# A change to a kernel

A Trainium2 kernel in raw Bass. Each change is traced through the code before it is run; then its result is given, and at the end why.

## The inputs

From the reference program:

~~~python
D_MODEL = 2048
BATCH = 1
SEQ = 256
DEPTH = 1
N_MIXERS = 2
HEAD_DIM = 128
GDN_QK_HEADS = D_MODEL // HEAD_DIM
GDN_V_HEADS = 2 * GDN_QK_HEADS
GDN_CONV = 4
GDN_CHUNK = 64
GDN_DQK = GDN_QK_HEADS * HEAD_DIM
GDN_DV = GDN_V_HEADS * HEAD_DIM
GDN_CONV_CH = 2 * GDN_DQK + GDN_DV
GDN_IN = GDN_CONV_CH + GDN_DV + 2 * GDN_V_HEADS
NSA_Q_HEADS = D_MODEL // HEAD_DIM
NSA_KV_HEADS = NSA_Q_HEADS // 4
NSA_GROUP = NSA_Q_HEADS // NSA_KV_HEADS
N_BRANCH = 3
CMP_LEN = 32
CMP_STRIDE = 16
SLC_LEN = 64
SLC_TOP = 16
WINDOW = 512
NSA_QBLOCK = 64
NSA_DQ = NSA_Q_HEADS * HEAD_DIM
NSA_DKV = NSA_KV_HEADS * HEAD_DIM
NSA_IN = NSA_DQ + 6 * NSA_DKV + NSA_Q_HEADS * N_BRANCH
_FF_RAW = -(-8 * D_MODEL // 3)
D_FF = -(-_FF_RAW // 256) * 256
ROPE_THETA = 10000.0
POS_OFFSET_MAX = 32768
LN_EPS = 1e-5
NORM_EPS = 1e-6
ALPHA_DN = (2 * DEPTH) ** 0.25
BETA_DN = (8 * DEPTH) ** -0.25
CHUNK = 64
CONV_WIDTH = D_MODEL
CONV_K = 3
SSM_WIDTH = D_MODEL // 2
SSM_GROUP = 16
SSM_STATE = 64
def setup_inputs(seed=0):
    out = dict(first_inputs(seed))
    for name, value in second_inputs(seed + 1).items():
        if name != "x":
            out[name + "_2"] = value
    return out
def setup_inputs(seed=0):
    import zlib
    import numpy as np
    out = dict(_drawn_inputs(seed))
    spreads = {}
    factors = {'mod_b': 4.884,
     'ln_b': 3.617,
     'gdn_norm_w': 3.353,
     'norm_g_2': 5.887,
     'a_re_2': 64.0,
     'a_im_2': 64.0,
     'log_dt_2': 64.0,
     'b_re_2': 64.0,
     'b_im_2': 64.0,
     'c_re_2': 64.0,
     'c_im_2': 64.0,
     'b_glu_2': 200.0,
     'final_g_2': 22.039,
     'd_skip_2': 4.817,
     'w_glu_2': 7.005,
     'w_out_b_2': 4.262}
    for name, (base, spread) in spreads.items():
        noise = np.random.default_rng([zlib.crc32(name.encode()), seed]).standard_normal(out[name].shape)
        drawn = base * np.exp(spread * noise) if base else spread * noise
        out[name] = __import__('jax').numpy.asarray(drawn.astype(out[name].dtype))
    for name, factor in factors.items():
        out[name] = (out[name] * factor).astype(out[name].dtype)
    return out
~~~

## The kernel

This version passes the check below. Parts that the changes do not touch are left out, as marked.

~~~python
import math
from contextlib import ExitStack
import concourse.bass as bass
import concourse.mybir as mybir
F32 = mybir.dt.float32
F32R = mybir.dt.float32r
ALU = mybir.AluOpType
ACT = mybir.ActivationFunctionType
P = 128
T = 256
TT = T // P
D = 2048
KD = D // P
NH = 32
NQK = 16
NIT = NQK // 2
VH = 4
GQ, GK, GV, GZ, GB, GA = 0, 2048, 4096, 8192, 12288, 12320
FF = 5632
KF = FF // P
PAIRS = 32
ALPHA = 2.0 ** 0.25
LN_EPS = 1e-5
EPS = 1e-6
LEVELS = (2, 4, 8, 16, 32)
BIG = -1.0e30
V_MODB, V_C, V_FG = 0, 96, 112
V_LNG, V_LNB, V_NG, V_CW2 = 128, 160, 192, 208
V_CW = 256
V_NW, V_BGLU, V_DSK = 512, 513, 521
V_ROWS = (128, 128, 128, 128, 17)
def order(*names):
    return {n: i + 1 for i, n in enumerate(names)}
PEO = order("ssq", "rows", "gram", "ktok", "vt1", *[f"{a}{s}" for s in LEVELS for a in ("x", "tx")],
            "u32", "x64", "ux64", "v0", "md0", "s", "o0", "r", "qs", "v1", "o1", "md1")
VO = order("qn", "qkn", "dt", "lt", "lm", "at", "us1", "tc",
           *[f"{a}{s}" for s in LEVELS for a in (("x", "t", "us") if s < 32 else ("x", "t"))],
           "x64", "u64", "md0", "o0", "rhs1", "o1", "oz", "md1", "on", "og")
AO = order("rnq", "rn", "exp", "kg", "vtok", "u1", "z", *[f"u{s}" for s in LEVELS], "v0", "s", "qs", "v1", "qkv", "rstd")
GO = order("rowm")
LN_QSCALE = -0.5 * math.log(128.0)
N_VEC = 12
NCH = 24
N_GDN = NCH * (NIT + 1)
RING = 3
PAUSE = (3, 4, 23)
PIECES = ((0, 2), (2, 4), (4, 8), (8, 12), (12, 16))
FIRST_PAUSE = (1, 4, 23)
LATE = NIT * 8 + 24
LATE_AT = {12: 3, 13: 4, 14: 5, 15: 6, 16: 7}
CK_FF = 40
CK_FB = CK_FF + 16
CK_FD = CK_FB + 24 * (KF // 4 - 1)
CK_HYB = CK_FD + 8
CK_MIX = CK_HYB + 32
CK_GA = CK_MIX + 128
CK_GLU = CK_GA + 8
CK_TAIL = CK_GLU + 8
CK_LAST = CK_TAIL + 3 * 28
CK_O = CK_LAST + 20
CK_END = CK_O + 32
AHEAD = 3
LAST_DOWN = ((0, 0), (0, 1), (1, 0), (1, 1), (0, 2), (1, 2), (0, 3), (1, 3))
W_GDN = 128 * (NIT + 1)
def out_chunk(t):
    if t < 8:
        return t // 2 % 2, 12 + 2 * (t // 4) + t % 2, t in (5, 7)
    return 2 + (t - 8) // 16, (t - 8) % 16, (t - 8) % 16 == 15
FIRST = [(g, 2 * c + i) for c in range(4) for g in range(3) for i in range(2)]
def chunk_of(g, n):
    return FIRST[n] if isinstance(g, int) and g == 0 else (n // 8, n % 8)
def gdn_bytes(g, n):
    return sum(32 if chunk_of(g, m)[0] == 0 else 16 for m in range(n % 4, n + 1, 4))
C_V, C_BG, C_CG, C_ZA, C_U, C_ZB, C_GA, C_GB = 0, 2048, 4096, 6144, 8192, 9216, 10240, 12288
MAGIC = 12582912.0
LN2_HI = 0.693359375
LN2_LO = math.log(2.0) - LN2_HI
TURN = (6.28125, 0.0019350051879882812, 2 * math.pi - 6.28125 - 0.0019350051879882812)
AO0 = 1
# ... lines 80 to 87 stand in the diff
        return [("mod", t) for t in range(a, b)]
    def chunk(n):
        return [("chunk", n)]
    def cols(s):
        return [("cols", s)]
    return [
        chunk(0) + mods(9, 11) + chunk(1) + mods(11, 12) + chunk(2) + cols(2) + chunk(3) + mods(12, 16)
        + chunk(4) + cols(3) + chunk(5) + mods(16, 18),
        chunk(6) + mods(18, 19) + chunk(7) + mods(19, 20) + chunk(8) + cols(4) + chunk(9) + mods(20, 24)
        + chunk(10) + cols(5) + chunk(11) + mods(24, 26),
        chunk(12) + mods(26, 28) + chunk(13) + cols(6) + chunk(14) + mods(28, 29) + chunk(15) + mods(29, 32) + cols(7)
        + chunk(16) + chunk(17),
        [("chunk", n) for n in range(18, NCH)],
    ]
def loads_order():
    def beside(first, until, *at):
        return [x for t in range(first, until) for x in [("mod", t)] + [("chunk", n) for n, m in at if m == t]]
    return [
        [("chunk", 0)] + beside(9, 18, (1, 9), (2, 10), (3, 11), (4, 14), (5, 15)),
        [("chunk", 6)] + beside(18, 26, (7, 18), (8, 19), (9, 19), (10, 22), (11, 23)),
        [("chunk", 12)] + beside(26, 32, (13, 26), (14, 27), (15, 28), (16, 31), (17, 31)),
        [("chunk", n) for n in range(18, NCH)],
    ]
OPENING = opening_order()
LOADS = loads_order()
def build(nc, A, out):
    ctx = ExitStack()
    with ctx:
        def sb(name, shape, dt=F32):
            return ctx.enter_context(nc.sbuf_tensor(name, shape, dt))
        def sem(name):
            return ctx.enter_context(nc.semaphore(name))
        ident = sb("ident", [P, P])
        ones = sb("ones", [P, P])
        mneg = sb("mneg", [P, P])
        m1t = sb("m1t", [P, P])
        masks = sb("masks", [P, 6, P])
        msk = {s: masks[:, i, :] for i, s in enumerate(LEVELS)}
        vc = sb("vc", [P, 640])
        cwv = vc[:, V_CW:V_CW + 256].rearrange("p (a t) -> p a t", a=4)
        identc = masks[:, 5, 0:64]
        pick4 = masks[:, 5, 64:64 + NH]
        modt = sb("modt", [P, 96])
        cst = sb("cst", [P, 4])
        sc1p = sb("sc1p", [P, KD])
        condt = sb("condt", [P, KD])
        x_at = nc.sbuf_base
        xT = sb("xT", [P, KD, T])
        h_at = nc.sbuf_base
        sb("hT", [P, KD, T])
        wr_at = nc.sbuf_base
        wr = sb("wr", [P, 10, 1024])
        ARENA = 31900
        arena_at = nc.sbuf_base
        arena = sb("arena", [P, ARENA])
        at = [0]
        def take(*shape):
            n = 1
            for s in shape:
                n *= s
            v = arena[:, at[0]:at[0] + n]
            at[0] += n
            assert at[0] <= ARENA, at
            names = "abcd"[:len(shape)]
            return v.rearrange(f"p ({' '.join(names)}) -> p {' '.join(names)}",
                               **{k: s for k, s in zip(names[:-1], shape[:-1])}) if len(shape) > 1 else v
        oT = take(NH, T)
        xtok = oT[:, 0:16, :].rearrange("p a b -> p (a b)").rearrange("p (t n) -> p t n", t=TT)
        vstage = oT[:, 16:19, :].rearrange("p a b -> p (a b)")[:, 0:640].rearrange("p (t n) -> p t n", t=5)
        mw = [take(4, 512) for _ in range(2)]
        acc = take(2, 512)
        mod_at = [at[0] + 2048 * i for i in range(3)]
        late_at = at[0]
        pend = take(8, T)
        zpend = take(VH, T)
        qk = take(4, T)
        vT = take(VH, T)
        zt = take(8, P)
        Xb = take(8, P)
        tb_at = at[0]
# ... lines 168 to 180 left out
        vtok = take(8, P)
# ... lines 182 to 355 left out
        s_pe = sem("s_pe")
        s_v = sem("s_v")
        s_a = sem("s_a")
# ... lines 359 to 363 left out
        s_vv, s_aa, s_gg = sem("s_vv"), sem("s_aa"), sem("s_gg")
# ... lines 365 to 439 left out
            def link(ins):
                n[0] += 1
                ins.then_inc(own, 1)
                eng.wait_ge(own, n[0])
# ... lines 444 to 459 left out
        def _(sp):
# ... lines 461 to 465 left out
            def gdn_load(g, c):
                sp.wait_ge(s_low, g * NCH + (c + 1))
                grp, kp = chunk_of(g, c)
                dst, k = wraw[c % 4], slice(2 * kp, 2 * kp + 2)
                if grp == 0:
                    sp.dma_start(dst[:, :, 0:256], w_in[:, k, bass.ds(g * 256 + GQ, 256)]).then_inc(s_w[c % 4], 16)
                    sp.dma_start(dst[:, :, 256:512], w_in[:, k, bass.ds(g * 256 + GK, 256)]).then_inc(s_w[c % 4], 16)
                else:
                    sp.dma_start(dst, w_in[:, k, bass.ds(g * 512 + (GV if grp == 1 else GZ), 512)]).then_inc(s_w[c % 4], 16)
# ... lines 475 to 484 left out
            with sp.Fori(0, NIT - 1) as j:
                for c in range(NCH):
                    gdn_load(j + 1, c)
            for c in range(NCH):
                sp.wait_ge(s_low, NIT * NCH + (c + 1))
# ... lines 490 to 495 left out
            def load(j, per, c, src):
# ... lines 497 to 499 left out
                sp.dma_start(wraw[c % 4], src).then_inc(s_w[c % 4], 16)
            def loads(j, per, c, w, first, n, cols=0):
                for t in range(n):
                    src = w[:, 2 * t:2 * t + 2, first:]
                    load(j, per, c + t, src[:, :, bass.ds(cols, 512)])
# ... lines 505 to 508 left out
            for half in range(2):
                for g in range(2):
                    loads(0, 0, 4 * half + 2 * g, w_out[:, 24 + 4 * half:28 + 4 * half, :], 512 * g, 2)
# ... lines 512 to 543 left out
            for i, (t, half) in enumerate(((0, 0), (0, 1), (1, 1))):
                sp.wait_ge(s_fin, i + 1)
                cols = slice(1024 * half, 1024 * half + 1024)
# ... lines 547 to 549 left out
        def _(pool):
            link, restart = chain(pool, s_gg)
            def mod_load(base, t):
                pool.wait_ge(s_acc, base + (t - 1))
                k = t % 4
                pool.dma_start(mw[t % 2], mod_w[:, 4 * k:4 * k + 4, bass.ds(base * 128 + (t // 4) * 512, 512)])\
                    .then_inc(s_mw[t % 2], 16)
            def late_load(i):
                k = 2 * i
                pool.dma_start(late[i], mod_w[:, k:k + 2, LATE * 128 + 512:LATE * 128 + 1024]).then_inc(s_lw[i], 16)
# ... lines 560 to 564 left out
            nc.gpsimd.affine_select(out=ident[:], in_=ident[:], compare_op=ALU.not_equal, fill=1.0, base=0,
# ... lines 566 to 574 left out
            nc.gpsimd.affine_select(out=mneg[:], in_=mneg[:], compare_op=ALU.is_ge, fill=BIG, base=0,
                                    pattern=[[1, P]], channel_multiplier=-1).then_inc(s_cst, 1)
            for s, m in [(1, m1t)] + list(msk.items()):
                link(nc.gpsimd.memset(m[:], 0.0))
                nb = P // (2 * s)
                half = m[:].rearrange("p (b two s) -> p b two s", two=2, s=s)
                v = half[:, :, 1, :] if s == 1 else half[:, :, 0, :]
                lo, hi = (0, 0) if s == 1 else (s, 2 * s - 1)
                link(nc.gpsimd.memset(v, 1.0))
                link(nc.gpsimd.affine_select(out=v, in_=v, compare_op=ALU.is_ge, fill=0.0, base=-lo,
                                             pattern=[[-2 * s, nb], [0, s]], channel_multiplier=1))
                nc.gpsimd.affine_select(out=v, in_=v, compare_op=ALU.is_ge, fill=0.0, base=hi,
                                        pattern=[[2 * s, nb], [0, s]], channel_multiplier=-1).then_inc(s_cst, 1)
            def batch(it, last=False):
# ... lines 589 to 592 left out
                for t in range(1, 22):
# ... lines 594 to 596 left out
                    if last:
                        if t in (7, 11):
                            mod_load(LATE, 2 + (t - 7) // 4)
                        if t in (12, 14, 16):
                            if t == 12:
                                pool.wait_ge(s_a, (NIT - 1) * len(AO) + AO0 + AO["u2"])
# ... lines 603 to 619 left out
            with pool.Fori(0, NIT - 1) as j:
                batch(j)
            batch(NIT - 1, True)
            restart()
            pool.wait_ge(s_v, NIT * len(VO))
# ... lines 625 to 662 left out
            def row_load(dst, src, sem):
                pool.dma_start(dst, src.unsqueeze(0).broadcast_to([P, D])).then_inc(sem, 16)
# ... lines 665 to 726 left out
        def _(pe):
            def tr(dst, src):
                n = src.shape[0]
                return nc.tensor.transpose(dst, src, ident[0:n, 0:n])
# ... lines 731 to 751 left out
            for t, n in enumerate(V_ROWS):
                dst = pd[0][:, 512 + t * P:512 + t * P + n] if t < 4 else pd[1][:, 512:512 + n]
                m = tr(dst, vstage[0:n, t, :])
# ... lines 755 to 812 left out
            def ochunk(c):
                if c == 12:
                    pe.wait_ge(s_cd, NIT * 2)
                pe.wait_ge(s_low, NIT * NCH + (c + 5))
# ... lines 817 to 819 left out
                for h in range(TT):
                    if c == 0:
                        pe.wait_ge(s_zo, 2 * NIT - 1 + h)
# ... lines 823 to 859 left out
            def delta(it):
                bp, bv, ba, bg = it * len(PEO), it * len(VO), it * len(AO), it * len(GO)
                def V(name): pe.wait_ge(s_v, bv + VO[name])
                def Ac(name): pe.wait_ge(s_a, ba + AO0 + AO[name])
# ... lines 864 to 899 left out
                def block(bank, half, i):
                    col = 512 * (i // 4) + 64 * (i % 4)
                    return bank[64 * half:64 * half + 64, col:col + 64]
# ... lines 903 to 930 left out
                for s in LEVELS:
                    V(f"x{s}")
                    Ac(f"u{s // 2}")
                    if s == 2:
                        Ac("vtok")
                    for b, n in each_block():
                        half, i = crossed(b, n)
                        r = slice(64 * half, 64 * half + 64)
# ... lines 939 to 968 left out
                for h in range(VH):
                    m = nc.tensor.matmul(pd[0][:, h * P:(h + 1) * P], Ub[:, h, :], vtok[:, h, :], start=True, stop=True)
# ... lines 971 to 1004 left out
                m.then_inc(s_pe, 1 if it < NIT - 1 else 2)
                if it < NIT - 1:
# ... lines 1007 to 1025 left out
            for j in range(1, NIT - 1):
                steps = beside(delta(j), steps, lambda c: gchunk(j + 1, c))
            steps = beside(delta(NIT - 1), steps, ochunk)
# ... lines 1029 to 1082 left out
            for t in range(CK_FF - 1):
# ... lines 1084 to 1096 left out
                if t == 2:
                    pe.wait_ge(s_v, NIT * len(VO))
# ... lines 1099 to 1118 left out
                if t == 22:
                    pe.wait_ge(s_acc, LATE + 8)
# ... lines 1121 to 1132 left out
            def flip(n, p, src, bank):
                pe.wait_ge(s_xn, 5 * n + p + 1)
                for k in range(*PIECES[p]):
                    for h in range(TT):
                        m = tr(bank[:, k % 4 * T + h * P:k % 4 * T + (h + 1) * P], src[:, h, k * P:(k + 1) * P])
# ... lines 1138 to 1145 left out
            def normed(n, t, src, bank):
                if t == 2:
                    pe.wait_ge(s_ap, 9)
                    flip(n, 3, src, bank)
                if t == 4:
                    pe.wait_ge(s_hx, 5 * n + 2)
                    flip(n, 4, src, pd[0])
# ... lines 1153 to 1235 left out
            def flip_tokens(src):
                for k in range(4):
                    for h in range(TT):
                        m = tr(pg[1][:, k * T + h * P:k * T + (h + 1) * P], halves(fl(src))[:, h, k * P:(k + 1) * P])
# ... lines 1240 to 1316 left out
        def _(act):
# ... lines 1318 to 1320 left out
            with nc.allow_non_contiguous_dma("small vectors"):
                rows = []
                def vrow(col, src):
                    n = src.shape[0]
                    tile, r = col // P, col % P
                    assert r + n <= P
                    rows.append((vstage[r:r + n, tile, :], src))
# ... lines 1328 to 1342 left out
                for dst, src in rows:
                    act.dma_start(dst, src).then_inc(s_vec, 16)
# ... lines 1345 to 1407 left out
            def z_out(g, half):
                first_g = isinstance(g, int) and g == 0
                if half == 0 and not first_g:
# ... lines 1411 to 1413 left out
                cut = slice(512 * half, 512 * half + 512)
# ... lines 1415 to 1419 left out
            def silu_v(g):
                act.wait_ge(s_cd, g * 2 + 2)
                a(vT.rearrange("p a b -> p (a b)"), pend[:, 4:8, :].rearrange("p a b -> p (a b)"), ACT.Silu).then_inc(s_a, 1)
            def silu_z(g):
                act.wait_ge(s_zo, 2 * g + 2)
                a(zt.rearrange("p a b -> p (a b)"), zpend.rearrange("p a b -> p (a b)"), ACT.Silu).then_inc(s_a, 1)
            def delta(it, more):
# ... lines 1427 to 1437 left out
                a(pd[0][:, 0:512], pd[0][:, 0:512], ACT.Exp, scale=-0.5, bias=cst[:, 2:3]).then_inc(s_a, 1)
                a(pd[0][:, 512:1024], pd[0][:, 512:1024], ACT.Exp, scale=-0.5).then_inc(s_a, 1)
# ... lines 1440 to 1445 left out
                a(dTb.rearrange("p a b -> p (a b)"), dTb.rearrange("p a b -> p (a b)"), ACT.Exp).then_inc(s_a, 1)
# ... lines 1447 to 1450 left out
                a(vtok[:, 0:VH, :].rearrange("p a b -> p (a b)"), pd[0][:, 512:1024], ACT.Copy).then_inc(s_a, 1)
                yield
                PEw("vt1")
                a(vtok[:, VH:8, :].rearrange("p (a b) t -> p a (b t)", a=2),
                  pd[0][:].rearrange("p (a c) -> p a c", a=2)[:, :, 256:512], ACT.Copy).then_inc(s_a, 1)
                def cross(s):
                    V(f"us{s}")
                    a(Uc[0:64, 0:4, :], heads(Us)[64:P, :, 0, :], ACT.Copy)
                    a(Uc[64:P, 0:4, :], heads(Us)[0:64, :, 1, :], ACT.Copy).then_inc(s_a, 1)
# ... lines 1460 to 1463 left out
                for s in LEVELS:
                    if s < 32:
                        cross(s)
                    else:
# ... lines 1468 to 1471 left out
                        a(Uc[0:64, 0:4, :], pd[0][0:64, 512:768].rearrange("p (n t) -> p n t", t=64), ACT.Copy)\
                            .then_inc(s_a, 1)
# ... lines 1474 to 1477 left out
                m.then_inc(s_a, 1)
                yield
                PEw("s")
                a(Sb.rearrange("p a b -> p (a b)"), pd[1][:, 0:512], ACT.Copy).then_inc(s_a, 1)
# ... lines 1482 to 1485 left out
                m.then_inc(s_a, 1)
# ... lines 1487 to 1492 left out
                m.then_inc(s_a, 1)
# ... lines 1494 to 1496 left out
                else:
                    act.wait_ge(s_a, it * len(AO) + AO0 + AO["v1"])
                    act.sem_inc(s_a, 1)
# ... lines 1500 to 1509 left out
                a(rstd, rstd, ACT.Exp, scale=-0.5).then_inc(s_a, 1)
# ... lines 1511 to 1531 left out
            def beside(j, taps=True):
                steps = delta(j, taps)
                for t in range(1, 24):
# ... lines 1535 to 1547 left out
                    if isinstance(j, int) and j == NIT - 2 and t in OUT_EARLY:
# ... lines 1549 to 1572 left out
            with act.Fori(0, NIT - 2) as j:
                beside(j)
                turn(j)
            beside(NIT - 2)
            turn(NIT - 2)
            beside(NIT - 1, False)
            act.wait_ge(s_pk, N_GDN + 3)
            high(0, 0, 2)
            act.wait_ge(s_v, (NIT - 1) * len(VO) + VO["og"])
# ... lines 1582 to 1689 left out
            def gelu():
                act.wait_ge(s_yt, 10)
                a(fl(yb), fl(yb), ACT.Gelu_apprx_tanh).then_inc(s_gel, 1)
            def out_ga(j, per, c):
                used(j, per, c)
                if not isinstance(j, int):
                    act.wait_ge(s_m, j + 2)
                a(fl(gat), pg[0][:], ACT.Sigmoid).then_inc(s_gate, 1)
            def out_gb(j, per, c, n):
                used(j, per, c)
                act.wait_ge(s_ms, n + 1)
                a(fl(gbt), pd[1][:], ACT.Sigmoid).then_inc(s_gb, 1)
            def out_glu(i):
                used(0, 0, CK_GLU + 4 * i + 3)
                for n in range(4):
                    k = 4 * i + n
                    m = a(glu[:, k, :], (pd[1], pg[1])[i][:, n * T:(n + 1) * T], ACT.Sigmoid,
                          bias=vc[:, V_BGLU + k:V_BGLU + k + 1])
                m.then_inc(s_glu, 1)
            def ya_high(c):
                act.wait_ge(s_yg, 2)
                a(fl(ya_s[0][:, 4 * c:4 * c + 4, :]), fl(yaT[:, 4 * c:4 * c + 4, :]), ACT.Copy).then_inc(s_yah, 1)
            stream(0, 0, CK_GA, 8, {0: gelu, 7: lambda: out_ga(0, 0, CK_GA + 7)})
            stream(0, 0, CK_GLU, 8, {3: lambda: out_glu(0), 7: lambda: out_glu(1)})
            stream(0, 0, CK_TAIL, 28, {**{t: (lambda t=t: ya_high(t)) for t in range(4)},
                                       7: lambda: out_gb(0, 0, CK_TAIL + 7, 0),
                                       27: lambda: (act.wait_ge(s_m, 2), out_ga(0, 0, CK_TAIL + 27))})
            with act.Fori(1, 3) as j:
                stream(j, 28, CK_TAIL, 28, {7: lambda: out_gb(j, 28, CK_TAIL + 7, j),
                                            27: lambda: out_ga(j, 28, CK_TAIL + 27)})
            stream(0, 0, CK_LAST, 20, {7: lambda: out_gb(0, 0, CK_LAST + 7, 3)})
            nc.scalar.preload_act_table_set("natural_log_exp_and_others")
            def squares_o(g):
                act.wait_ge(s_x3, g + 1)
                for t in range(TT):
                    link(a(sqo, res[:, t, 512 * g:512 * (g + 1)], ACT.Square, accum_out=ssq2[:, t, g:g + 1]))
                act.sem_inc(s_sq, 1)
                for t in range(TT):
                    link(a(ssq1[:, t:t + 1], ssq2[:, t, g:g + 1], ACT.Identity, scale=1.0 / D,
                           bias=ssq1[:, t:t + 1] if g else cst[:, 0:1]))
            def inverse_o(t):
                act.wait_ge(s_x3, 4 + t)
                link(a(sqo, res[:, t, 1536:2048], ACT.Square, accum_out=ssq2[:, t, 3:4]))
                link(a(rs[:, t:t + 1], ssq2[:, t, 3:4], ACT.Ln, scale=1.0 / D, bias=ssq1[:, t:t + 1]))
                a(rs[:, t:t + 1], rs[:, t:t + 1], ACT.Exp, scale=-0.5).then_inc(s_rs, 1)
            restart()
            stream(0, 0, CK_O, 32, {8 * g + 12: (lambda g=g: squares_o(g)) for g in range(3)})
            for t in range(TT):
                inverse_o(t)
            act.wait_ge(s_rs, 8)
            act.wait_ge(s_fg, 3)
            a(res[:, 1, 0:1024], res[:, 1, 0:1024], ACT.Copy, scale=rs[:, 1:2]).then_inc(s_fa, 1)
            act.wait_ge(s_fa, 1)
            act.dma_start(out[0, P:T, 0:1024], res[:, 1, 0:1024]).then_inc(s_out, 16)
        @block.vector
        def _(dve):
            v = nc.vector
            link, restart = chain(dve, s_vv)
            stt = v.scalar_tensor_tensor
            def mod_column(s):
                dve.wait_ge(s_cs, s + 1)
                i = 4 * MOD_SEQ[s]
                v.tensor_tensor(modt[:, i:i + 4], pd[0][:, 0:4], vc[:, V_MODB + i:V_MODB + i + 4], ALU.add)\
                    .then_inc(s_mc, 1)
            def hidden_first(c):
                dve.wait_ge(s_mc, 2 * c + 2)
                v.tensor_scalar(sc1p[:, 4 * c:4 * c + 4], modt[:, KD + 4 * c:KD + 4 * c + 4], 1.0, None, ALU.add)\
                    .then_inc(s_mt, 1)
                dve.wait_ge(s_mt, c + 1)
                if c == 0:
                    dve.wait_ge(s_a0, A0["x3"])
                for k in range(4 * c, 4 * c + 4):
                    m = v.tensor_scalar(xT[:, k, :], xT[:, k, :], sc1p[:, k:k + 1], modt[:, k:k + 1], ALU.mult, ALU.add)
                m.then_inc(s_h1, 1)
            def hidden_low(c):
                dve.wait_ge(s_h2, c + 1)
                x4, h4, l4 = (b[:, 4 * c:4 * c + 4, :].rearrange("p a b -> p (a b)") for b in (xT, h_s[0], h_s[1]))
                v.tensor_tensor(l4, x4, h4.bitcast(F32), ALU.subtract).then_inc(s_h3, 1)
            def first_low(n):
                dve.wait_ge(s_hi, n + 1)
# ... lines 1770 to 1787 stand in the diff
                    m.then_inc(s_acc, 1)
                    dve.wait_ge(s_acc, base + t + 1)
            def late_half(i):
                dve.wait_ge(s_lw[i], 16)
                for k in range(2):
                    kk = 2 * i + k
                    if kk == 0:
                        m = v.tensor_scalar(late_acc, late[i][:, k, :], condt[:, kk:kk + 1], None, ALU.mult)
                    else:
                        m = stt(out=late_acc, in0=late[i][:, k, :], scalar=condt[:, kk:kk + 1], in1=late_acc,
                                op0=ALU.mult, op1=ALU.add)
                    if kk < 15:
                        link(m)
                    else:
                        m.then_inc(s_acc, 4)
            def gate_weights():
                dve.wait_ge(s_wb1, 1)
                for w in range(2):
                    m = v.tensor_tensor(gate_cols(wb[1][:], w), gate_cols(wba, 1 - w), gate_cols(wb[0][:].bitcast(F32), w),
                                        ALU.subtract)
                m.then_inc(s_wb2, 1)
            dve.sem_inc(s_low, 4)
            dve.sem_inc(s_acc, 32)
            dve.wait_ge(s_cst, 1)
            v.tensor_reduce(sel, ident[:].rearrange("p (a b) -> p a b", b=32)[:, :, 0], mybir.AxisListType.X, ALU.add)\
                .then_inc(s_sel, 1)
            restart()
            dve.wait_ge(s_a0, A0["vec"])
            link(v.tensor_copy(cwc[:, :, 0:2], cwv[:, :, 0:2]))
            link(v.tensor_copy(cwc[:, :, 2:4], cwv[:, :, 16:18]))
            v.tensor_copy(cwc[:, :, 4:8], cwv[:, :, 32:36]).then_inc(s_v0, 1)
            mod_column(0)
            gate_weights()
            dve.wait_ge(s_cst, N_CST)
            v.tensor_copy(m1t[64:P, 0:64], m1t[64:P, 64:P])
            v.tensor_copy(identc[0:64], ident[0:64, 0:64])
            v.tensor_copy(identc[64:P], ident[64:P, 64:P])
            for n in range(4):
                v.tensor_copy(pick4[NH * n:NH * (n + 1)], ident[NH * n:NH * (n + 1), NH * n:NH * (n + 1)])
            link(v.tensor_copy(masks[64:P, 0:5, 0:64], masks[64:P, 0:5, 64:P]))
            mod_column(1)
            for c in range(4):
                hidden_first(c)
                first_low(6 * c)
                hidden_low(c)
                first_low(6 * c + 1)
                first_low(6 * c + 2)
                if c < 3:
                    first_low(6 * c + 3)
                    mod_column(2 * c + 2)
                    first_low(6 * c + 4)
                    first_low(6 * c + 5)
                    mod_column(2 * c + 3)
            dve.wait_ge(s_cst, N_CST)
            def conv(g, grp):
                for sh in range(1, 4):
                    if sh == 1:
                        dve.wait_ge(s_cv, g * 8 + 4 * grp + 4)
                    for n in range(4):
                        tile = grp * 4 + n
                        m = stt(out=pend[:, tile, sh:T], in0=pg[grp][:, n * T:(n + 1) * T - sh],
                                scalar=cwc[:, 3 - sh, tile:tile + 1], in1=pend[:, tile, sh:T],
                                op0=ALU.mult, op1=ALU.add)
                    if sh < 3:
                        link(m)
                    else:
                        m.then_inc(s_cd, 1)
                    yield
            def squares(it):
                dve.wait_ge(s_qk, it + 1)
                fq = qk.rearrange("p a b -> p (a b)")
                v.tensor_tensor(sqb, fq, fq, ALU.mult).then_inc(s_sq1, 1)
            v.memset(Ub[64:P, :, 0:64], 0.0)
            gxv = lambda r: gx[0:NH, r, :]
            link(v.memset(gxv(0), 1.0))
            dve.wait_ge(s_a0, A0["sp"])
            link(stt(out=gxv(1), in0=aT[0:NH], scalar=0.0, in1=bT[0:NH], op0=ALU.max, op1=ALU.add))
            link(v.tensor_scalar(gxv(1), gxv(1), alog[0:NH, 2:3], -1.0, ALU.mult, ALU.mult))
            for c in range(TT):
                link(v.tensor_tensor_scan(gx[0:NH, 3, c * P:(c + 1) * P], gx[0:NH, 0, c * P:(c + 1) * P],
# ... lines 1868 to 1886 left out
            def delta(it, mods):
                bp, ba, bv = it * len(PEO), it * len(AO), it * len(VO)
                def PEw(name): dve.wait_ge(s_pe, bp + PEO[name])
                def Ac(name): dve.wait_ge(s_a, ba + AO0 + AO[name])
# ... lines 1891 to 1913 left out
                for b in range(2):
                    r = slice(64 * b, 64 * b + 64)
                    m = v.tensor_tensor(Us[r], lTb[r, :, r], m1t[r, 0:64].unsqueeze(1).broadcast_to([64, 8, 64]),
                                        ALU.mult)
                done(m)
                for b in range(4):
                    m = v.tensor_tensor(aTb[:, 2 * b:2 * b + 2, :],
                                        pd[1][:, 512 + b * P:512 + (b + 1) * P].unsqueeze(1).broadcast_to([P, 2, P]),
                                        dTb[:, 2 * b:2 * b + 2, :], ALU.mult)
                done(m)
                yield
                dve.wait_ge(s_v, bv + VO["lm"])
                done(v.tensor_tensor(Us, identc.unsqueeze(1).broadcast_to([P, 8, 64]), Us, ALU.subtract))
                dve.wait_ge(s_v, bv + VO["us1"])
                done(v.transpose(Tc, Us))
                yield
                for s in LEVELS:
                    PEw(f"x{s}")
                    done(v.tensor_tensor(four(Xc), compact(pd[1]),
                                         msk[s][:, 0:64].unsqueeze(1).unsqueeze(1).broadcast_to([P, 2, 4, 64]), ALU.mult))
                    yield
                    PEw(f"tx{s}")
                    done(v.tensor_tensor(heads(Tc), heads(Tc), by_n(compact(pd[1])), ALU.subtract))
                    if s < 32:
                        dve.wait_ge(s_v, bv + VO[f"t{s}"])
                        done(v.transpose(Us, Tc))
                    yield
                PEw("x64")
                done(v.tensor_copy(Xc[:, 0:4, :].rearrange("p a b -> p (a b)"), pd[1][:, 0:256]))
                yield
                PEw("ux64")
                done(v.tensor_scalar(heads(Ub[0:64, :, 64:P]), by_n(compact(pd[1])[0:64]), -1.0, None, ALU.mult))
                yield
                PEw("md0")
                mod_sum(it, 0)
                PEw("o0")
                done(v.tensor_copy(ob[:, 0:VH, :].rearrange("p a b -> p (a b)"), pd[1][:, 512:1024]))
                yield
                PEw("r")
                for h in range(VH):
                    m = stt(out=rhs1[:, h, :], in0=pd[0][:, h * P:(h + 1) * P], scalar=tkc[:, 5, h:h + 1],
                            in1=vtok[:, VH + h, :], op0=ALU.mult, op1=ALU.add)
                done(m)
                yield
                if not mods:
                    low(0, 0, 0)
                PEw("o1")
                Ac("qs")
                done(v.tensor_tensor(ob[:, VH:8, :].rearrange("p a b -> p (a b)"),
                                     ob[:, VH:8, :].rearrange("p a b -> p (a b)"), pd[0][:, 0:512], ALU.add))
                dve.wait_ge(s_v, bv + VO["o1"])
                Ac("z")
                done(v.tensor_tensor(oz, ob, zt, ALU.mult))
                if mods:
                    squares(it + 1)
                if mods:
                    PEw("md1")
                    mod_sum(it, 1)
                else:
                    low(0, 0, 1)
                    dve.wait_ge(s_v, bv + VO["oz"])
                    dve.sem_inc(s_v, 1)
                dve.wait_ge(s_v, bv + VO["oz"])
                Ac("rstd")
                done(v.tensor_tensor(oz, oz, rstd.unsqueeze(2).broadcast_to([P, 8, P]), ALU.mult))
                yield
            def mod_sum(it, i):
                v.tensor_reduce(modt[:, bass.ds(it * 8 + 32 + 4 * i, 4)],
                                pd[0][:, 512:1024].rearrange("p (q t) -> p q t", t=P), mybir.AxisListType.X,
                                ALU.add).then_inc(s_v, 1)
            def finish(it):
                dve.wait_ge(s_ot, it + 1)
                v.tensor_scalar(oT[:, bass.ds(it * VH, VH), :].rearrange("p h (c t) -> p c h t", c=TT),
                                pd[1][:].rearrange("p (c h t) -> p c h t", c=TT, h=VH), vc[:, V_NW:V_NW + 1], None,
                                ALU.mult).then_inc(s_v, 1)
            def o_low(i):
                dve.wait_ge(s_oh, i + 1)
                k = slice(4 * i, 4 * i + 4)
                v.tensor_tensor(fl(o_s[1][:, k, :]), fl(oT[:, k, :]), fl(o_s[0][:, k, :]).bitcast(F32),
                                ALU.subtract).then_inc(s_os, 1)
# ... lines 1994 to 2001 stand in the diff
                for t in range(18):
                    next(steps, None)
                    if t == 5:
                        first = conv(j + 1, 0)
                    if 5 <= t < 8:
                        next(first)
                    if t == 13:
                        second = conv(j + 1, 1)
                    if 13 <= t < 16:
                        next(second)
                    mods(j, t)
                    if isinstance(j, int) and t == 16:
                        o_low(0)
                        o_low(1)
            with dve.Fori(0, NIT - 2) as j:
                iteration(j)
                finish(j)
            iteration(NIT - 2)
            finish(NIT - 2)
            def low(j, per, c):
                dve.wait_ge(s_hc, j * per + (c + 1))
                v.tensor_tensor(wl[c % 4][:], wraw[c % 4], wh[c % 4][:].bitcast(F32), ALU.subtract).then_inc(s_lc, 1)
            def stream(j, per, c, n, events={}):
                for t in range(n):
                    if not (isinstance(j, int) and c + t + AHEAD >= CK_END):
                        low(j, per, c + t + AHEAD)
                    if t in events:
                        events[t]()
            def used(j, per, c):
                dve.wait_ge(s_ck, j * per + (c + 5))
            dve.sem_inc(s_lc, 4)
            steps = delta(NIT - 1, False)
            for t in range(18):
                next(steps, None)
                if t in LATE_LOWS:
# ... lines 2037 to 2043 stand in the diff
            dve.wait_ge(s_v, (NIT - 1) * len(VO) + VO["md0"])
            link(v.tensor_tensor(modt[:, 32:92], modt[:, 32:92], vc[:, V_MODB + 32:V_MODB + 92], ALU.add))
            finish(NIT - 1)
            low(0, 0, 2)
            o_low(7)
            def factors():
                restart()
                lng, lnb = vc[:, V_LNG:V_LNG + KD], vc[:, V_LNB:V_LNB + KD]
                link(v.tensor_scalar(sc2p, modt[:, 4 * KD:5 * KD], 1.0, None, ALU.add))
                link(v.tensor_tensor(g1, lng, sc2p, ALU.mult))
                link(v.tensor_tensor(b1, lnb, sc2p, ALU.mult))
                link(v.tensor_tensor(b1, b1, modt[:, 3 * KD:4 * KD], ALU.add))
                ng = vc[:, V_NG:V_NG + KD]
                v.tensor_tensor(g2n, vc[:, V_LNG + KD:V_LNG + 2 * KD], ng, ALU.mult)
                link(v.tensor_tensor(b2n, vc[:, V_LNB + KD:V_LNB + 2 * KD], ng, ALU.mult))
                restart()
            def wide(row, g):
                return row[:, 512 * g:512 * (g + 1)].unsqueeze(1).broadcast_to([P, TT, 512])
            def scaled(g, bank, row):
                link(v.tensor_tensor(halves(bank), halves(bank), wide(row, g), ALU.mult))
            def stats(g):
                for t in range(TT):
                    link(v.bn_stats(bst[:, t, g, :], res[:, t, 512 * g:512 * (g + 1)]))
            def stats_last(t):
                link(v.bn_stats(bst[:, t, 3, :], res[:, t, 1536:2048]))
                v.bn_aggr(mv[:, t, :], bst[:, t].rearrange("p a b -> p (a b)")).then_inc(s_mv, 1)
            def normalise(dst, p):
                k0, k1 = PIECES[p]
                cut = slice(P * k0, P * k1)
                for t in range(TT):
                    m = v.tensor_scalar(dst[:, t, cut], res[:, t, cut], mv[:, t, 0:1], rs[:, t:t + 1], ALU.subtract,
                                        ALU.mult)
                m.then_inc(s_xn, 1)
            def parts(dst, k, src):
                link(v.tensor_copy(fl(dst[0][:, k, :]), fl(src)))
                return v.tensor_tensor(fl(dst[1][:, k, :]), fl(src), fl(dst[0][:, k, :]).bitcast(F32), ALU.subtract)
            def split_up(n, p, tmp, k0, k1):
                dve.wait_ge(s_hx, 5 * n + p + 1)
                c = k0 // 4
                parts(h_s, slice(k0, k1), tmp[c % len(tmp)][:, k0 - 4 * c:k1 - 4 * c, :]).then_inc(s_hn, (k1 - k0) // 2)
            ts, tt = v.tensor_scalar, v.tensor_tensor
            are, aim, ldt, dt, xr, th, r, phi, sn, sh, tA, tB, tC, tD, cs, den = (prm[:, i, :] for i in range(16))
            tint = prm[:, 16, :].bitcast(mybir.dt.int32)
            def mul(o, x, y): link(tt(o, x, y, ALU.mult))
            def log_steps():
                dve.wait_ge(s_raw, 48)
                v.tensor_copy(araw[0:PAIRS, 2, :].rearrange("p (g q) -> p g q", g=2),
                              ldraw[0:PAIRS, :].unsqueeze(2).broadcast_to([PAIRS, 2, 64])).then_inc(s_vx, 1)
            def exp(o, x):
                yield link(ts(tA, x, -104.0, 89.0, ALU.max, ALU.min))
                yield link(ts(tB, tA, 1.0 / math.log(2.0), MAGIC, ALU.mult, ALU.add))
                yield link(ts(tB, tB, MAGIC, None, ALU.subtract))
                yield link(stt(out=tA, in0=tB, scalar=-LN2_HI, in1=tA, op0=ALU.mult, op1=ALU.add))
                yield link(stt(out=tA, in0=tB, scalar=-LN2_LO, in1=tA, op0=ALU.mult, op1=ALU.add))
                yield link(ts(tC, tA, 1.0 / math.factorial(8), None, ALU.mult))
                for n in range(7, 0, -1):
                    yield link(stt(out=tC, in0=tC, scalar=1.0 / math.factorial(n), in1=tA, op0=ALU.add, op1=ALU.mult))
                yield link(ts(tB, tB, 127.0, 0.0, ALU.add, ALU.max))
                yield link(ts(tint, tB, 8388608.0, None, ALU.mult))
                yield link(stt(out=o, in0=tC, scalar=1.0, in1=prm[:, 16, :], op0=ALU.add, op1=ALU.mult))
            def angles():
                dve.wait_ge(s_ap, 2)
                yield from exp(dt, ldt)
                yield mul(xr, are, dt)
                yield mul(th, aim, dt)
                yield from exp(rdec, xr)
                yield link(ts(tB, th, 1.0 / (2 * math.pi), MAGIC, ALU.mult, ALU.add))
                yield link(ts(tB, tB, MAGIC, None, ALU.subtract))
                yield link(stt(out=th, in0=tB, scalar=-TURN[0], in1=th, op0=ALU.mult, op1=ALU.add))
                yield link(stt(out=th, in0=tB, scalar=-TURN[1], in1=th, op0=ALU.mult, op1=ALU.add))
                yield link(stt(out=th, in0=tB, scalar=-TURN[2], in1=th, op0=ALU.mult, op1=ALU.add))
                ts(phi, th, 3.1415925, -3.1415925, ALU.min, ALU.max).then_inc(s_vx, 1)
            def inputs():
                dve.wait_ge(s_ap, 5)
                dve.wait_ge(s_braw, 64)
                yield link(stt(out=tD, in0=sh, scalar=-2.0, in1=sh, op0=ALU.mult, op1=ALU.mult))
                yield link(ts(cs, tD, 1.0, None, ALU.add))
                yield link(stt(out=tA, in0=rdec, scalar=-1.0, in1=cs, op0=ALU.add, op1=ALU.mult))
                yield link(tt(tA, tA, tD, ALU.add))
                yield mul(tB, rdec, sn)
# ... lines 2124 to 2214 left out
            def hidden_parts(it, bank=pd[0], dst=hg_s):
                restart()
                dve.wait_ge(s_ht, it + 1)
                link(v.tensor_copy(fl(dst[0][:, 0:4, :]), bank[:]))
                v.tensor_tensor(fl(dst[1][:, 0:4, :]), bank[:], fl(dst[0][:, 0:4, :]).bitcast(F32), ALU.subtract)\
# ... lines 2220 to 2487 left out
~~~

## The check

Each version is built for the chip and then run in the instruction-level simulator with its race detector on. The run must end, and the outputs must be finite and agree with the reference within bounds. A version can fail by a data race, a semaphore race, a deadlock, NaN or inf, wrong values, a read of memory that it has not written, or a refusal by the build. The simulator fills memory that was never written with NaN and refuses most reads of bytes that still belong to an earlier tile. The race detector takes semaphore waits and drains, with what follows from them, as order. Queue order serves between TensorE's matmuls and transposes, except in the row-tile case below; on another engine it does not order a compute instruction's write after an earlier compute instruction's read, whatever the distance. It also counts as data races, when nothing orders them, two engines on one PSUM bank and 32-partition quadrant, reads included; two matmuls from different row tiles of one tiling mode into one bank and quadrant; and two Pool instructions in which different Q7 cores both read or both write the same 16 partitions, the cores being counted from each operand's start partition. A wait on an engine's compute instruction covers its earlier compute instructions. Most reads of SBUF or PSUM bytes last written under another tensor's name are refused, padding included.

## Change 1, to the kernel above

~~~diff
--- before.py
+++ after.py
@@ -80,8 +80,9 @@
 N_CST = 1 + 4 + 1 + 1 + 6
 A0 = {"cond": 1, "vec": 3, "x0": 4, "x3": 7, "sp": 9, "eb": 10, "decay": 12, "tok": 15}
 V0 = {"cw": 1, "gc": 2, "gparts": 3, "beta": 4}
+MOD_HALVES = {0: (0, 1), **{t: (t - 1,) for t in range(3, 11)}, 11: (10, 11), 14: (12,), 15: (13,), 16: (14, 15)}
 LATE_LOWS = (0, 1, 2, 4, 6)
-LATE_HALVES = (0, 3, 5, 7, 9, 11, 12, 13)
+LATE_HALVES = (0, 3, 5, 7, 9, 11, 12, 14)
 MOD_SEQ = [c + 4 * i for c in range(4) for i in range(2)]
 def opening_order():
     def mods(a, b):
@@ -1770,18 +1771,23 @@
                 v.tensor_tensor(wl[n % RING][:], wraw[n % 4], wh[n % RING][:].bitcast(F32), ALU.subtract)\
                     .then_inc(s_low, 1)
             spare = pd[0][:, 512:1024]
-            def mod_half(base, t, half, held=()):
+            def mod_half(base, t, half, held=range(0)):
                 if half == 0:
                     dve.wait_ge(s_mw[t % 2], base * 8 + (16 * (t // 2 + 1) - 8 * 32))
                 for k in range(2 * half, 2 * half + 2):
                     kk = (t % 4) * 4 + k
                     kept = acc[:, (t // 4) % 2, :]
-                    src, dst = (spare if kk in held else kept), (spare if kk + 1 in held else kept)
-                    if kk == 0:
+                    aside = kk in held
+                    ends = aside and kk == held[-1]
+                    src, dst = (spare if aside else kept), (spare if aside and not (ends and held[0] == 0) else kept)
+                    if kk == 0 or aside and kk == held[0]:
                         m = v.tensor_scalar(dst, mw[t % 2][:, k, :], condt[:, kk:kk + 1], None, ALU.mult)
                     else:
                         m = stt(out=dst, in0=mw[t % 2][:, k, :], scalar=condt[:, kk:kk + 1], in1=src,
                                 op0=ALU.mult, op1=ALU.add)
+                    if ends and held[0] > 0:
+                        link(m)
+                        m = v.tensor_tensor(kept, kept, spare, ALU.add)
                     if k < 3:
                         link(m)
                 if half == 1:
@@ -1994,8 +2000,8 @@
             def mods(it, t):
                 if t == 3:
                     dve.wait_ge(s_a, it * len(AO) + AO0 + AO["vtok"])
-                for half in (0, 1) if t == 0 else (t - 1,) if 3 <= t < 17 else ():
-                    held = range(5, 16) if 2 <= half < 8 else range(1, 6) if 8 <= half < 11 else ()
+                for half in MOD_HALVES.get(t, ()):
+                    held = range(4, 16) if 2 <= half < 8 else range(8) if 8 <= half < 12 else range(0)
                     mod_half(it * 8 + 32, half // 2, half % 2, held)
             def iteration(j):
                 steps = delta(j, True)
@@ -2037,7 +2043,7 @@
                     o_low(2 + LATE_LOWS.index(t))
                 if t in LATE_HALVES:
                     n = LATE_HALVES.index(t)
-                    mod_half(LATE, n // 2, n % 2)
+                    mod_half(LATE, n // 2, n % 2, range(2, 12) if 1 <= n < 6 else range(0))
                 if t == 16:
                     for i in range(3):
                         late_half(i)
~~~

### Trace

1. Hunks in order.
 - Constants: new `MOD_HALVES` table; the last `LATE_HALVES` entry goes 13 to 14.
 - `mod_half`: `held` becomes a range. The first held `kk` starts a fresh sum in `spare = pd[0][:, 512:1024]`, the second bank of `pd[0]`. The last held `kk` either writes `kept` (`held[0] == 0`) or adds `spare` into `kept`.
 - `mods`: halves come from the table; held ranges become 4..15 and 0..7.
 - Last iteration: `mod_half(LATE, ...)` now gets `range(2, 12)` for n = 1..5, so it touches `spare` for the first time.

2. Values, `held = range(4, 16)`. Half 2 is tile 1, k = 0, kk = 4: `aside` holds and kk equals `held[0]`, so `tensor_scalar` writes `spare`. kk 5..14 accumulate spare to spare. At kk = 15 `ends` holds with `held[0] = 4`, so dst stays `spare`, `link(m)` waits, and `tensor_tensor(kept, kept, spare, ALU.add)` adds kk 0..3 from `acc[:, 0, :]`. No partial sum is lost.

3. Values, `range(8)`. Halves 8..11 are tiles 4 and 5, kk 0..7. kk = 0 writes `spare` fresh. At kk = 7 `ends and held[0] == 0` holds, so src is `spare` and dst is `acc[:, 1, :]`. Halves 12..15 continue in `kept` with kk 8..15. For `range(0)`, `aside` is False and no `held[0]` is evaluated, so there is no index error.

4. Values, `range(2, 12)`. kk 0, 1 (n = 0) go to `kept`. kk = 2 (n = 1) starts `spare`. kk = 11 (n = 5, k = 3) ends with the add. kk 12..15 go to `kept`. The sum is complete.

5. Legality and same-engine order. The new add has one PSUM input (`spare`) and an fp32 SBUF output; `tensor_scalar` writes fp32 into PSUM. The Trainium skill's PSUM page allows one PSUM tensor input and 4-byte writes on the Vector engine. Each step with k < 3 is linked, and a k = 3 step ends with `m.then_inc(s_acc, 1)` and `dve.wait_ge(s_acc, base + t + 1)`. The extra link precedes the add's read of `spare`. Vector against Vector is therefore ordered.

6. Does the table keep every half once and in order? t = 0: 0, 1; t = 3..10: 2..9; t = 11: 10, 11; t = 14: 12; t = 15: 13; t = 16: 14, 15. All sixteen, rising. `mod_load` of tile t waits `base + (t - 1)`, which is tile t - 2 finished. Half 10 at t = 11 needs tile 5, whose load needs tile 3 (half 7, t = 8). Half 14 needs tile 7, whose load needs tile 5 (t = 11). These printed edges form no cycle; the rest of the Pool batch is left out.

7. Does the regular window collide at its far end? The printed delta has 17 segments; with one more yield among its unprinted lines, the 18 `next` calls put x2 at t = 3, x32 at 11 and t32 at 12. Half 11 now sits at t = 11, still ahead of t32 in Vector order. ACT's s = 32 branch reads `pd[0][0:64, 512:768]`, the PE's `u32` product. The PE's wait before it is unprinted, but previously half 10 already used `spare` at t = 11, after `x32` was signalled. The new accesses therefore fall in the same interval between `x32` and `t32`.

8. The near end in regular iterations. ACT reads this bank for `vtok`: `pd[0][:, 512:1024]`, and then, after `PEw("vt1")`, columns 256:512 of each half. `mods` opens the window with `if t == 3: dve.wait_ge(s_a, ... AO["vtok"])`, ahead of half 2. That line orders the ACT reads before the first `spare` write.

9. The near end in the last iteration. n = 1 runs at t = 3 through `mod_half(LATE, 0, 1, range(2, 12))`. `mods` is not called here, and the last-iteration loop shows only `next(steps, None)`, `o_low`, `mod_half` and `late_half`. half is 1, so not even the `s_mw` wait applies. Does anything else order ACT's `vt1` read before the kk = 2 write into `spare`?

10. Candidate: the x2 segment. At t = 3 the Vector engine waits `PEw("x2")`. The PE's `vt1` comes before `x2`, so the PE's write of the bank is covered, but ACT's copy out after `vt1` is not implied by it. The PE's own `Ac("u1")` and `Ac("vtok")` stand after `V("x2")`, which this same Vector segment signals. They gate `tx2`, not `x2`, so they come too late to cover kk = 2.

11. Candidate: ACT's `u1`. `cross(1)` follows the `vt1` copy and waits `V("us1")`, signalled at t = 2, but nothing printed on the Vector side awaits `u1` before t = 3. Candidate: `o_low(4)` at t = 2 waits `s_oh >= 5`. Who raises `s_oh`, and whether the fifth increment lies after the `vt1` copy, is left out, as are the first waits of `delta`. The explicit `vtok` wait in `mods` suggests `delta` alone does not give it.

12. Effect of the missing edge. The Vector engine writes `pd[0]` columns 512:1024 on all partitions while ACT may be reading columns 768:1024 of the same bank and quadrants. The Trainium skill's PSUM page makes any two engines on one bank and quadrant at once a collision. It would also overwrite V rows not yet copied.

13. Remaining places. `LATE_HALVES` last entry at t = 14 finishes tile 3, so `s_acc` reaches 88 + 4 = 92 before the Vector engine's `PEw("md0")` at t = 15; no loop closes there. LATE's last `spare` access, n = 5 at t = 11, also precedes t32.

14. Weighing. Arithmetic, links, loads and the regular window close. The riskiest new access is the LATE kk = 2 write into `spare` at t = 3, for which no printed wait on ACT's `vtok` read exists; only an unseen `s_oh` or `delta` edge could order it. The forecast is a data race on the second bank of `pd[0]`.

Verdict before the run: it fails with a data race (chance of passing: 36 in 100).

### Result

The version failed with a data race.

~~~text
PsumBankConflict: PSUM bank conflict (core 0): DVE WRITE(pd0) and the earlier Activation READ(pd0) both use PSUM bank 5, partitions 0-31, and nothing orders them: the earlier instruction is Activation instruction #717 and engine DVE is only synchronized with Activation instructions through #713.
Prior Instruction I-16794 : ACT Activation wait:S[s_pe]>=194 out=[dt.float32@arena_set+26112:[[31900, 128], [1, 512]]] in=[dt.float32@pd0_set+256:[[1024, 128], [512, 2], [1, 256]], 0, 1, 0] func=ActivationFunctionType.Copy  update:S[s_a]++1
Current Instruction I-19008 : DVE TensorScalarPtr out=[dt.float32@pd0_set+512:[[1024, 128], [1, 512]]] in=[dt.float32@arena_set+9216:[[31900, 128], [1, 512]], dt.float32@condt_set+2:[[16, 128], [1, 1]]] op0=AluOpType.mult reverse0=False op1=AluOpType.bypass reverse1=False apply_transpose=False is_tensor_scalar_addr=False is_scalar_tensor_tensor=False is_tensor_tensor_scan=False negate_second_output=False  update:S[s_vv]++1
~~~

## Trying a fix

Step 9 found this fault. `s_pe` 194 is 7 × 27 + 5, `vt1` of the last iteration. The Activation read, #717, is its second `vtok` copy. The `TensorScalarPtr` with `condt` offset 2 is kk = 2; Vector order reaches only #713. The wait in `mods` is missing there.

~~~diff
--- before.py
+++ after.py
@@ -2044,4 +2044,6 @@
                 if t in LATE_HALVES:
                     n = LATE_HALVES.index(t)
+                    if n == 1:
+                        dve.wait_ge(s_a, (NIT - 1) * len(AO) + AO0 + AO["vtok"])
                     mod_half(LATE, n // 2, n % 2, range(2, 12) if 1 <= n < 6 else range(0))
                 if t == 16:
~~~

The wait puts both `vtok` copies before kk = 2 and before all later accesses to `spare`, as `mods` does in the other iterations. It adds no increment, so no count moves. A cycle would need Activation's copies to await Vector work after t = 3; their order in the other iterations speaks against it, though part of the last iteration's Activation code is left out. The far end at t = 11 stays ahead of `t32`. Passing is likely. Chance of passing: 88 in 100.

The patched version passed the check.

The run confirms that the added wait closes the race in the simulator and that no second fault or deadlock lay behind it; the patched version was not run on a chip. The patch cures the fault with the order it lacked and keeps the whole change. It gives up the freedom of the last iteration's half 1 to run ahead of Activation's second `vtok` copy. The printed lines show no other place to mend.

## Why change 1 failed

Two engines may not use one PSUM bank and 32-partition quadrant unordered, reads included; the rule is in the check's description and rests on the Trainium skill's PSUM page. Before the change the LATE calls passed no `held`, so their sums stayed in `acc` and needed no order against Activation's `vtok` copies. A chip is exposed too: overlapping accesses raise `PSUM_COLLISION` and spoil data, and the write could replace uncopied columns.

The trace in hindsight. Steps 9 and 10 decided it. The result settles the doubt left in step 11: neither `s_oh` nor the first waits of `delta` order the pair. Step 7 rested on an assumed extra yield and on the PE's unprinted wait; the pass of the patched version agrees with it in the simulator. The placing of x2 at t = 3 in step 10 rests on the same assumption.

To carry over. When a helper is made to use a shared PSUM bank from a second call site, check that the order which guards the first call site, by the same wait or by another, also holds on the new path before the first access to that bank.
